# A change to a kernel

A Trainium2 kernel in raw Bass. Each change is traced through the code before it is run; then its result is given, and at the end why.

## The inputs

From the reference program:

~~~python
D_MODEL = 2048
BATCH = 1
SEQ = 256
DEPTH = 2
CHUNK = 64
N_A = max(1, DEPTH // 2)
N_B = DEPTH - N_A
EPS = 1e-6
PLE_DIM = 256
D_FF = 4 * D_MODEL
SSM_EXPAND = 2
D_INNER = SSM_EXPAND * D_MODEL
SSM_HEADDIM = 64
SSM_HEADS = D_INNER // SSM_HEADDIM
SSM_GROUPS = 8
SSM_STATE = 128
CONV_W = 4
GN = SSM_GROUPS * SSM_STATE
CONV_DIM = D_INNER + 2 * GN
IN_PROJ_DIM = D_INNER + CONV_DIM + SSM_HEADS
MLA_HEADS = 16
QK_NOPE = 128
QK_ROPE = 64
QK_HEAD = QK_NOPE + QK_ROPE
V_HEAD = 128
Q_LORA = 512
KV_LORA = 512
ROPE_THETA = 10000.0
Q_BLOCK = 128
kernel_name = 'yoco_mamba2_mla_hybrid'
~~~

The reference program's inputs, by name, type and shape:

~~~text
x: float32 [1, 256, 2048]
p: float32 [2, 1, 256, 256]
positions: int32 [1, 256]
ln_mix: float32 [2, 2048]
ln_mlp: float32 [2, 2048]
mlp_w1: float32 [2, 2048, 8192]
mlp_w2: float32 [2, 8192, 2048]
ple_norm: float32 [2, 2048]
ple_gate_w: float32 [2, 2048, 2048]
ple_proj_w: float32 [2, 256, 2048]
ssm_in_w: float32 [1, 2048, 10304]
ssm_conv_w: float32 [1, 4, 6144]
ssm_conv_b: float32 [1, 6144]
ssm_dt_bias: float32 [1, 64]
ssm_a_log: float32 [1, 64]
ssm_d: float32 [1, 64]
ssm_norm: float32 [1, 4096]
ssm_out_w: float32 [1, 4096, 2048]
kv_in_norm: float32 [2048]
w_dkv: float32 [2048, 512]
ckv_norm: float32 [512]
w_kr: float32 [2048, 64]
w_uk: float32 [512, 2048]
w_uv: float32 [512, 2048]
k_nope_norm: float32 [128]
k_rope_norm: float32 [64]
w_dq: float32 [1, 2048, 512]
cq_norm: float32 [1, 512]
w_uq: float32 [1, 512, 3072]
q_nope_norm: float32 [1, 128]
q_rope_norm: float32 [1, 64]
mla_out_w: float32 [1, 2048, 2048]
~~~

## The kernel

This version passes the check below. Parts that the changes do not touch are left out, as marked.

~~~python
import math
from contextlib import ExitStack
from itertools import chain
import numpy as np
import concourse.bass as bass
from concourse import mybir
F32, F32R, BF16, I32 = mybir.dt.float32, mybir.dt.float32r, mybir.dt.bfloat16, mybir.dt.int32
ALU, ACT, AX = mybir.AluOpType, mybir.ActivationFunctionType, mybir.AxisListType
P = 128
TOK, NT = 256, 2
D = 2048
KT = D // P
D_FF = 4 * D
PLE = 256
EPS = 1e-6
D_INNER, HEADS, HDIM, GROUPS, STATE, CONV_W = 2 * D, 64, 64, 8, 128, 4
# ... lines 17 to 22 left out
MH, NOPE, ROPE, VH, LORA = 16, 128, 64, 128, 512
# ... lines 24 to 27 left out
SCALE = float(QH) ** -0.5
# ... lines 29 to 34 stand in the diff
Q2 = QUAD * QH - 512
# ... lines 36 to 42 stand in the diff
    first = sum(BLOCKS[:r])
# ... lines 44 to 47 left out
V_MIX, V_MLP, V_PLE, V_KVIN, V_CKV, V_CQ, V_KN, V_QN = 0, 32, 64, 96, 112, 116, 120, 121
# ... lines 49 to 52 left out
class Walk:
    def __init__(self, eng):
        self.eng, self.k, self.busy = eng, {}, {}
    def at(self, name, k, div=1):
        return k // div
    def tick(self, name):
        k = self.k.get(name, 0)
        self.k[name] = k + 1
        return k
    def now(self, name, less=0):
        return self.at(name, self.k.get(name, 0) - less)
    def skip(self, name, n=1):
        self.k[name] = self.k.get(name, 0) + n
def trunk_kernel(nc, x, p, positions, ln_mix, ln_mlp, mlp_w1, mlp_w2, ple_norm, ple_gate_w, ple_proj_w,
# ... lines 67 to 70 left out
    with ctx:
        def sb(name, shape, dt=F32):
            return ctx.enter_context(nc.sbuf_tensor(name, shape, dt))
        def sem(name):
            return ctx.enter_context(nc.semaphore(name))
        NH = NT * QUAD
        h = sb("h", [P, NT, D])
        xa_both = sb("xa", [P, KT, 2, TOK], F32R)
        xa = xa_both[:, :, 0], xa_both[:, :, 1]
        ya = sb("ya_hi", [P, KT, TOK], F32R), sb("ya_lo", [P, KT, TOK], F32R)
        raw = sb("raw", [P, RAW, 2, 512])
        w_hi, w_lo = sb("w_hi", [P, SPL, 2, 512], F32R), sb("w_lo", [P, SPL, 2, 512], F32R)
        pt = sb("pt_hi", [P, 2, TOK], F32R), sb("pt_lo", [P, 2, TOK], F32R)
        ident, upper = sb("ident", [P, P]), sb("upper", [P, P])
        identb = sb("identb", [P, P], BF16)
        amask = sb("amask", [P, 3 * P], BF16)
        vt = sb("vt", [P, 4 * P])
# ... lines 88 to 90 left out
        ssq, rstd = sb("ssq", [P, 6, NT, NB]), sb("rstd", [P, 6, NT])
        power, rstd_sq = sb("power", [P, 7, 16]), sb("rstd_sq", [P, 2, NT])
        r_sb, sq_sb, tmp = sb("r_sb", [P, NT, 512]), sb("sq_sb", [P, NT, 512]), sb("tmp", [P, 4, TOK])
# ... lines 94 to 97 left out
        at = [0]
# ... lines 99 to 109 left out
        late = at[0]
# ... lines 111 to 120 left out
        at[0] = 0
        vrows, pos_f, freq = part(4, P), part(NT), part(HALF)
        ang, turns = part(NT, HALF), part(NT, HALF)
        at[0] = late
        pad = [part(NT, HEADS) for _ in range(4)]
        at[0] = 0
        prj, p_sb = part(NT, D), part(NT, PLE)
        at[0] = 0
# ... lines 129 to 137 left out
        kr_tm, krp = part(NT, ROPE), part(NT, P)
        krow_t = prob_t[0:ROPE, 0:TOK]
        ksq = sqf[:, :, 0:512]
# ... lines 141 to 150 stand in the diff
        halves = {"A": acc_a[:, :, :], "B": acc_b[:, :, :], "M": mid_both[:, :, :],
# ... lines 152 to 154 left out
        dt_t = sq_sb[0:HEADS, 0, 0:TOK]
        pairs = lambda v: v[:, :].rearrange("p (a b) -> p a b", a=2)
        first_psum = ((tp[:, 0:2], tp[:, 2:4]), (pairs(mid[0]), pairs(mid[1])),
                      (pairs(bank[0]), pairs(bank[1])), (tp[:, 0:2], tp[:, 2:4]))
# ... lines 159 to 165 stand in the diff
            "used",
# ... lines 167 to 216 left out
            "Tyt",
# ... lines 218 to 223 stand in the diff
            "crs",
# ... lines 225 to 235 left out
            "pe",
# ... lines 237 to 242 stand in the diff
        def c512(start):
            return slice(start, start + 512)
        def row_tiles(weight):
            return weight.rearrange("(r p) n -> p r n", p=P)
        def narrow(v):
            return v.rearrange("p k n -> p (k n)").rearrange("p (k n) -> p k n", n=64)
        @block.sync
        def _(sp):
            w = Walk(sp)
            def load(view, dst=lambda v: v):
# ... lines 253 to 255 left out
                sp.dma_start(dst(raw[:, g % RAW]), view).then_inc(s_raw[g % RAW], 16)
            def unit(weight, cols, r0=0):
                v = row_tiles(weight)
                for k in range(KT // 2):
                    load(v[:, r0 + 2 * k:r0 + 2 * k + 2, cols])
            def out_blocks_in(blocks):
                v = row_tiles(out_w)
                for u, _ in blocks:
                    g, n = divmod(u, NB)
                    for k in range(2):
                        load(v[:, 4 * g + 2 * k:4 * g + 2 * k + 2, c512(512 * n)])
# ... lines 267 to 281 stand in the diff
                         allow_slow_non_contiguous=True).then_inc(S["loads"], 16)
# ... lines 283 to 343 left out
            out_rows(range(4, 12, 2), range(NB))
# ... lines 345 to 350 stand in the diff
            def own(ins):
                ins.then_inc(S["po"], 1)
                w.tick("po")
                pool.wait_ge(S["po"], w.now("po"))
# ... lines 355 to 364 left out
            pool.affine_select(out=ident[:, :], in_=ident[:, :], compare_op=ALU.not_equal, fill=1.0,
                               base=0, pattern=[[-1, P]], channel_multiplier=1).then_inc(S["setup"], 1)
# ... lines 367 to 409 left out
            pool.wait_ge(S["vt"], 2)
# ... lines 411 to 413 left out
            for i in range(GROUPS):
                for b in range(NT):
                    pool.dma_start(dec_all[:, b * GH * P:(b + 1) * GH * P],
                                   cs_dram[b, i * (GH * P):(i + 1) * (GH * P)].partition_broadcast(P))\
# ... lines 418 to 424 stand in the diff
                pool.wait_ge(S["ys"], i + 1)
# ... lines 426 to 442 left out
            root(small[:, 4:6], ROPE, small[:, 10:12]).then_inc(S["crs"], 1)
            for i in range(QUADS):
                pool.wait_ge(S["st"], 2 * i + 1)
                root(small[:, 16:32], None, small[:, 48:64]).then_inc(S["qrs"], 1)
                pool.wait_ge(S["st"], 2 * i + 2)
# ... lines 448 to 458 stand in the diff
            def split(cols=512):
                g = w.tick("G")
                act.wait_ge(s_raw[g % RAW], w.at("G", g, RAW) * 16 + 16)
                if g >= SPL:
# ... lines 463 to 472 stand in the diff
                def job(before):
                    act.wait_ge(S["used"], w.at("G", before + late))
                    for t in range(NT):
                        scale = 1.0 if n is None else rstd[:, n, t:t + 1]
                        last = act.activation(dst(t), acc[pair][t][:, 0:dst(t).free_size()], func, scale=scale)
                    w.tick(signal)
                    last.then_inc(S[signal], 1)
                return job
            def act_hi(dst, src=None, event=None):
                def job(before=None):
                    name = event or "tm"
                    act.wait_ge(S[name], w.at(name, w.tick(name) + 1))
                    w.tick("ahi")
                    act.activation(dst, tmp[:, :, :] if src is None else src, ACT.Copy)\
                        .then_inc(S["ahi"], 1)
                return job
            def squares(src, dst, signal):
                if "junk" in w.busy:
                    name, k = w.busy["junk"]
                    act.wait_ge(S[name], w.at(name, k))
# ... lines 493 to 495 left out
                last.then_inc(S[signal], 1)
            def sums(n, blk, event="hadd"):
                def job(before=None):
                    if event == "hadd":
                        act.wait_ge(S["hadd"], w.at("hadd", w.tick("hadd") + 1))
                    squares(lambda t: h[:, t, c512(512 * blk)], lambda t: ssq[:, n, t, blk:blk + 1], "sums")
# ... lines 502 to 510 stand in the diff
                def job(before):
                    act.wait_ge(S["used"], before + late)
                    src = acc[pair][0][0:HEADS, 0:TOK] if pair else dt_psum
                    act.activation(dst, src, ACT.Copy).then_inc(S["nt"], 1)
                return job
            def rope_sines(before):
# ... lines 517 to 519 left out
            def softplus(before):
# ... lines 521 to 564 left out
            def cb_between(before=None):
                act.wait_ge(S["Tcb"], w.at("Tcb", w.tick("Tcb") + 1))
                w.tick("off")
                act.activation(cbo, tflat[:, P:2 * P], ACT.Copy).then_inc(S["off"], 1)
            def y_sums(before=None):
                act.wait_ge(S["yg"], w.at("yg", w.tick("yg") + 1))
# ... lines 571 to 573 left out
            def conv_jobs(pair, taps, dst):
                return {3: [rows_out(pair)], 5: [conv_first(taps)], 7: [conv_silu(dst)]}
# ... lines 576 to 588 stand in the diff
                if n == 2:
                    weights(None)
# ... lines 591 to 597 stand in the diff
            unit(conv_jobs("B", gcv, xs_t))
            unit({3: [gate_z("A"), decays], 4: [cb_between]})
            unit({0: [y_sums], 3: [rows_out("B", True)], 5: [act_hi(tiles(ya, 0))], 6: [conv_first(gcv)]})
            for r in range(GROUPS - 2):
# ... lines 602 to 607 left out
                else:
                    unit({0: [] if r == 2 else [conv_silu(xs_t)], 3: [gate_z(z_before)]}, halves=6)
                    unit({0: [decays], 2: [cb_between]})
# ... lines 611 to 617 stand in the diff
                n = 1 + 3 * layer
                def middle(j):
                    def second_term(before):
                        act.wait_ge(S["used"], before)
                        for m, half in enumerate((pp[0] + "M", "T" + pp[1])[j % 2]):
                            w.tick("r")
                            act.activation(k_t[:, 2 * m:2 * m + 2], halves[half][:, :, TOK:2 * TOK], ACT.Copy)                                .then_inc(S["r"], 1)
# ... lines 625 to 634 left out
                act.dma_start(p_sb, p[layer, 0].rearrange("(t p) n -> p t n", p=P)).then_inc(S["pin"], 16)
# ... lines 636 to 639 left out
                    unit(jobs)
# ... lines 641 to 647 stand in the diff
                        if layer and j:
                            act.wait_ge(S["hadd"], w.at("hadd", w.tick("hadd") + 1))
                        take_gate(before)
                    return job
# ... lines 652 to 654 left out
                jobs = {m: [own_before(product(m + 1), 4)] for m in range(3)}
# ... lines 656 to 670 stand in the diff
            def take_c(dst, pair, col):
                def job(before):
                    act.wait_ge(S["rs"], 4)
                    if pair:
                        take(dst, pair, "ev", n=3)(before)
                        act.wait_ge(S["ev"], w.now("ev"))
                    else:
                        act.wait_ge(S["Tn"], 2)
                        for t in range(NT):
                            last = act.activation(dst(t), tbank[:, t * ROPE:(t + 1) * ROPE], ACT.Copy,
                                                  scale=rstd[:, 3, t:t + 1])
                        last.then_inc(S["kt"], 1)
# ... lines 683 to 692 stand in the diff
            def squared(dst, src, sums_read):
                act.wait_ge(S["ev"], w.now("ev"))
# ... lines 695 to 720 left out
            def exps(j):
                act.wait_ge(S["mx"], w.tick("mx") + 1)
# ... lines 723 to 729 left out
            def prob_copy():
                act.wait_ge(S["Tpt"], w.tick("Tpt") + 1)
                w.tick("ptc")
# ... lines 733 to 753 stand in the diff
            keys(0, 7)
# ... lines 755 to 863 left out
        def _(dve):
            w = Walk(dve)
            def own(ins):
                ins.then_inc(S["dv"], 1)
                w.tick("dv")
                dve.wait_ge(S["dv"], w.now("dv"))
            def on(event, n=None):
                dve.wait_ge(S[event], w.at(event, w.tick(event) + 1))
            def signal(ins, event):
                w.tick(event)
                ins.then_inc(S[event], 1)
            def rest(cols=512):
                g = w.tick("G")
# ... lines 877 to 886 stand in the diff
                return dst[0][:, 4 * blk:4 * blk + 4], dst[1][:, 4 * blk:4 * blk + 4]
            def lo(dst, src=None):
                def job(before=None):
                    on("ahi")
                    signal(dve.tensor_tensor(dst[1], tmp[:, :, :] if src is None else src,
                                             dst[0].bitcast(F32), ALU.subtract), "act")
                return job
            def gain(col, event="Th"):
                def job(before=None):
                    on(event)
                    g = gng if col is None else vt[:, col:col + 4]
                    signal(dve.tensor_tensor(tmp[:, :, :], tp[:, :, :],
                                             g.unsqueeze(2).to_broadcast([P, 4, TOK]), ALU.mult), "tm")
                return job
# ... lines 901 to 918 left out
            dve.tensor_copy(vt[:, V_MIX:V_MLP], mix_psum[:, 0:V_MLP - V_MIX]).then_inc(S["vt"], 1)
            dve.wait_ge(S["vt"], 1)
            def other_rows(before):
                on("Tv")
                for n, cols in enumerate(V_ROWS):
                    skip = V_MLP if n == 0 else 0
                    last = dve.tensor_copy(vt[:, P * n + skip:P * n + cols], rows_psum[:, P * n + skip:P * n + cols])
                last.then_inc(S["vt"], 1)
                dve.wait_ge(S["vt"], 2)
# ... lines 928 to 934 stand in the diff
                                             g.unsqueeze(2).to_broadcast([P, 2, TOK]), ALU.mult)
# ... lines 936 to 941 stand in the diff
# ... lines 942 to 1044 left out
            def y_norm(before=None):
# ... lines 1046 to 1049 left out
            def y_gain(before=None):
                gain(None, "Tyt")()
            def y_lo(slot):
                return lo(tiles(ya, slot))
# ... lines 1054 to 1068 stand in the diff
            unit({0: [parameters, exponents], 3: [x_dt], 6: [decay_cb]})
            unit({0: [y_gate], 2: [y_norm], 5: [y_gain, y_lo(0)], 7: [conv_taps(gcv, (1,))]})
            for r, blocks in enumerate(OUT_ROUNDS):
                adds = [add(pair, u % NB, 2 * m + 2) for m, (u, pair) in enumerate(blocks)]
                if len(blocks) == 4:
                    late = {0: [conv_taps(gcv, (2,))], 1: [conv_taps(gcv, (3,))]} if r == 0 else {}
# ... lines 1075 to 1077 left out
                else:
                    unit({2: [parameters, exponents], 5: [adds[0]]}, halves=6)
                    unit({0: [x_dt], 1: [before_out(adds[1], 6)], 3: [before_out(adds[2], 6)], 4: [decay_cb],
                          7: [y_gate]})
# ... lines 1082 to 1089 stand in the diff
                def middle(j):
# ... lines 1091 to 1113 left out
            def gates(layer, pp):
                def gated(j):
                    def job(before):
                        on("gs")
                        if j == 0:
                            dve.wait_ge(S["pj"], 4 * layer + 4)
                        own(dve.tensor_tensor(r_sb[:, :, :], r_sb[:, :, :], prj[:, :, c512(512 * j)], ALU.mult))
                        v = h[:, :, c512(512 * j)]
                        signal(dve.tensor_tensor(v, v, r_sb[:, :, :], ALU.add), "hadd")
                    return job
                unit({3: [add_scaled(pp[1], 3, layer)]}, halves=4)
                unit({1: [gain(V_PLE + 16 * layer + 12)], 4: [lo(tiles(xa, 3))]})
# ... lines 1126 to 1144 stand in the diff
                    last = dve.tensor_scalar(v[:, t], v[:, t], small[:, col + t:col + t + 1], None, ALU.mult)
# ... lines 1146 to 1154 stand in the diff
                dve.tensor_tensor(a, v[0], cs, ALU.mult)
# ... lines 1156 to 1165 left out
            def rests(n):
                for _ in range(n):
                    rest(Q2 if w.k["G"] - start in SHORT else 512)
# ... lines 1169 to 1209 left out
            def out_lo(i, j):
                head = slice(i * QUAD + j, i * QUAD + j + 1)
# ... lines 1212 to 1222 stand in the diff
            rests(1)
            own(normalised(kr_tm, 10, 3))
            own(dve.tensor_tensor(kr_tm, kr_tm, bc[:, 4].unsqueeze(1).to_broadcast([P, NT, ROPE]), ALU.mult))
            two = lambda v: (v[:, :, 0:HALF], v[:, :, HALF:ROPE])
# ... lines 1227 to 1234 stand in the diff
            q_scaled()
# ... lines 1236 to 1324 left out
                  3: [gain(V_MLP + 16)], 4: [lo(tiles(xa, 0)), lambda before: out_add("B", 1, 61)],
                  5: [gain(V_MLP + 20)], 6: [lo(tiles(xa, 1)), lambda before: out_add("A", 2, 63)]}, halves=7)
# ... lines 1327 to 1330 left out
        def _(pe):
            w = Walk(pe)
            def hold(banks, event):
                for b in banks:
                    if b in w.busy:
                        name, k = w.busy[b]
                        pe.wait_ge(S[name], w.at(name, k))
                k = w.tick(event) + 1
                for b in banks:
                    w.busy[b] = event, k
            def on(event):
                pe.wait_ge(S[event], w.at(event + "'", w.tick(event + "'") + 1))
# ... lines 1343 to 1357 left out
            def chunk(*args):
                for _ in half_chunk(*args):
                    pass
            def narrow_chunk(x, dst):
                g = w.tick("G")
                pe.wait_ge(S["lo"], g + 1)
                hi, lo_ = narrow(w_hi[:, g % SPL]), narrow(w_lo[:, g % SPL])
                for k in range(KT):
                    pe.matmul(dst, hi[:, k], x[0][:, k], start=k == 0, stop=False)
                    pe.matmul(dst, lo_[:, k], x[0][:, k], start=False, stop=False)
                    mm = pe.matmul(dst, hi[:, k], x[1][:, k], start=False, stop=k == KT - 1)
                mm.then_inc(S["used"], 1)
            def turn_narrow(src, event):
                on("nt")
                hold("T", event)
                for t in range(NT):
                    last = pe.transpose(tbank[:, t * HEADS:(t + 1) * HEADS], src[:, t * P:t * P + P],
                                        ident[0:HEADS, 0:HEADS])
                last.then_inc(S["Tn"], 1)
            def unit(x, pair, event, jobs=None, need=None):
                hold(pair, event)
                for n in range(8):
                    if need and n % 2 == 0:
                        pe.wait_ge(S["act"], w.at("act", need[n // 2]))
                    chunk(x, 2 * n, pair, n == 0, n == 7)
                    for job in (jobs or {}).get(n, ()):
                        job()
            def flip(src, per, n, m):
                for j in range(n):
                    for t in range(m):
                        last = pe.transpose(per(j, t), src(j, t), ident[:, :])
                return last
            def feature(j, t):
                return tp[:, j, t * P:t * P + P]
            def turn_h(blk, updates):
                def job():
                    if updates:
                        pe.wait_ge(S["hadd"], updates)
                    hold("T", "act")
                    flip(lambda j, t: h[:, t, 512 * blk + P * j:512 * blk + P * j + P], feature, 4, NT)\
# ... lines 1398 to 1405 stand in the diff
                src = lambda j, t: h[:, t, 512 * blk + P * j:512 * blk + P * j + P]
# ... lines 1407 to 1424 stand in the diff
                pe.wait_ge(S["dt_a"], 1)
# ... lines 1426 to 1430 left out
            def turn_rows():
                on("xr")
                hold("T", "cv")
                flip(lambda j, t: r_sb[:, t, P * j:P * j + P], feature, 4, NT).then_inc(S["Tc"], 1)
# ... lines 1435 to 1458 left out
            def turn_y():
                on("yn")
                hold("T", "act")
                flip(lambda j, t: sq_sb[:, t, P * j:P * j + P], feature, 4, NT).then_inc(S["Tyt"], 1)
            def out_piece(blocks, jobs):
# ... lines 1464 to 1470 stand in the diff
                        for job in jobs.get(2 * m + k, ()):
                            job()
            pe.wait_ge(S["setup"], 2)
            pe.wait_ge(S["vt"], 2)
# ... lines 1475 to 1497 left out
            def needs(posted):
                return [w.k["act"] - posted + 1 + n for n in range(4)]
            def mlp(layer, pp, turns, posted):
# ... lines 1501 to 1527 left out
                base = 32 + 32 * layer + 12
                up(0, turns, needs(posted))
                for q in range(4):
                    for j in range(1, 4):
                        up(j)
                    done = w.k["act"]
# ... lines 1534 to 1540 left out
                unit(ya, pp[0], "hadd", {1: [turn_h(1, base + 2)], 4: [turn_p]})
# ... lines 1542 to 1560 stand in the diff
                    pe.wait_ge(S["cn"], n + 1)
# ... lines 1562 to 1575 stand in the diff
                    for k in (0, 2):
# ... lines 1577 to 1591 left out
            def fill(n):
                for _ in range(n):
                    next(steps)
# ... lines 1595 to 1638 left out
            def attend(i, plan):
# ... lines 1640 to 1667 left out
                fill(next(plan))
# ... lines 1669 to 1685 stand in the diff
            pe.wait_ge(S["act"], w.k["act"])
# ... lines 1687 to 1697 left out
def kernel(**inputs):
# ... lines 1699 to 1702 left out
    for name in _INS:
        a = np.ascontiguousarray(inputs[name])
        arrays[f"in_{name}"] = a
        args.append(nc.dram_tensor(f"in_{name}", a.shape, mybir.dt.from_np(a.dtype), kind="ExternalInput").ap())
# ... lines 1707 to 1710 left out
~~~

## The check

Each version is built for the chip and then run in the instruction-level simulator with its race detector on. The run must end, and the outputs must be finite and agree with the reference within bounds. A version can fail by a data race, a semaphore race, a deadlock, NaN or inf, wrong values, a read of memory that it has not written, or a refusal by the build. The simulator fills memory that was never written with NaN and refuses most reads of bytes that still belong to an earlier tile. The race detector takes semaphore waits and drains, with what follows from them, as order. Queue order serves between TensorE's matmuls and transposes, except in the row-tile case below; on another engine it does not order a compute instruction's write after an earlier compute instruction's read, whatever the distance. It also counts as data races, when nothing orders them, two engines on one PSUM bank and 32-partition quadrant, reads included; two matmuls from different row tiles of one tiling mode into one bank and quadrant; and two Pool instructions in which different Q7 cores both read or both write the same 16 partitions, the cores being counted from each operand's start partition. A wait on an engine's compute instruction covers its earlier compute instructions. Most reads of SBUF or PSUM bytes last written under another tensor's name are refused, padding included.

## Change 1, to the kernel above

~~~diff
--- before.py
+++ after.py
@@ -29,6 +29,8 @@
 NB = D // 512
 RAW, SPL = 8, 4
 MASKED = -1e30
+RUN_IN = 10, 3, 6
+FIRST_NEED = {0: 1, 1: 2, 2: 3, 4: 4, 6: 5}
 TINY = 1e-30
 CHUNK = 64
 SCRATCH = 9216
@@ -36,7 +38,8 @@
 STAT = 80
 SHORT = {3, 4, 11, 12, 19, 20, 31, 32}
 PI_IN = 3.1415925
-HADDS = 2 * (4 * NB + NB) + (GROUPS + 3) * NB
+HADDS = 2 * (4 * NB + NB) + (GROUPS + 3) * NB + 1
+LAST_PIECES = (0, 0, 512), (1, 0, 512)
 BLOCKS = (4, 4, 3, 3, 3, 3)
 X_PAIR, Z_PAIR = "BBABAB", "AABABA"
 def out_blocks(r):
@@ -141,10 +144,10 @@
         table = [part(NT, HALF) for _ in range(4)]
         acc_a, acc_b = [ctx.enter_context(nc.psum_tensor(f"acc_{n}", [P, 2, 512], F32)) for n in "ab"]
         bank = [acc_a[:, 0], acc_a[:, 1], acc_b[:, 0], acc_b[:, 1]]
-        acc = {"A": bank[0:2], "B": bank[2:4]}
         tp = ctx.enter_context(nc.psum_tensor("tp", [P, 4, TOK], F32))
         mid_both = ctx.enter_context(nc.psum_tensor("mid", [P, 2, 512], F32))
         mid = [mid_both[:, 0], mid_both[:, 1]]
+        acc = {"A": bank[0:2], "B": bank[2:4], "M": mid}
         tflat = tp[:, :, :].rearrange("p a b -> p (a b)")
         ttok = tflat.rearrange("p (t n) -> p t n", t=NT)
         tbank = tflat[:, 0:512]
@@ -159,7 +162,8 @@
         mix_psum, rows_psum, dt_psum = bank[3], mid[0], mid[1][0:HEADS, 0:TOK]
         first_tmp = (tmp[:, :, :], k_t, q_t, tmp[:, :, :])
         s_raw = [sem(f"loaded{n}") for n in range(RAW)]
-        s_x = [sem(f"x_in{n}") for n in range(NB)]
+        s_x0 = [sem(f"x_in0_{n}") for n in range(2)]
+        s_x = [None] + [sem(f"x_in{n}") for n in range(1, NB)]
         S = {n: sem(n) for n in (
             "hi",
             "lo",
@@ -218,6 +222,8 @@
             "outd",
             "pj",
             "gs",
+            "fin",
+            "krw",
             "ev",
             "kt",
             "csq",
@@ -237,6 +243,7 @@
             "pn",
             "Tpt", "ptc",
             "To")}
+        x_in = x[0].rearrange("(t p) n -> p t n", p=P)
         block = ctx.enter_context(nc.Block())
         taps_t = vt[:, V_CONV:V_CONV + 5 * CONV_TILES].rearrange("p (k c) -> p k c", k=CONV_W + 1)
         in_w, out_w = ssm_in_w[0], ssm_out_w[0]
@@ -267,15 +274,13 @@
             first = row_tiles(in_w)
             def first_chunk(k):
                 load(first[:, 2 * k:2 * k + 2, c512(COL_B)])
-            first_chunk(0)
             sp.dma_start(vrows[0:ln_mix.shape[0] * KT, 0], ln_mix.rearrange("l (a b) -> (l a) b", b=P))\
                 .then_inc(S["mix"], 16)
-            sp.wait_ge(s_x[1], 16)
-            first_chunk(1)
-            first_chunk(2)
-            sp.wait_ge(s_x[NB - 1], 16)
-            for k in range(3, KT // 2):
+            for k in range(KT // 2):
                 first_chunk(k)
+                if k in (2, 4):
+                    blk = k // 2 + 1
+                    sp.dma_start(h[:, :, c512(512 * blk)], x_in[:, :, c512(512 * blk)]).then_inc(s_x[blk], 16)
             for n, v in enumerate((ssm_dt_bias[0], ssm_a_log[0], ssm_d[0], q_rope_norm[0], k_rope_norm)):
                 sp.dma_start(bc[:, n], v.partition_broadcast(P)).then_inc(S["loads"], 16)
             sp.dma_start(pos_i[:, :], positions[0].rearrange("(t p) -> p t", p=P),
@@ -345,6 +350,16 @@
             out_rows(range(12, 16, 2), range(NB))
             mlp(1)
             gates(1)
+            o = out[0].rearrange("(t p) n -> p t n", p=P)
+            done = HADDS - NB
+            for n in range(NB - 1):
+                sp.wait_ge(S["hadd"], done + n)
+                sp.dma_start(o[:, :, c512(512 * n)], h[:, :, c512(512 * n)]).then_inc(S["outd"], 16)
+            for n, (t, a, b) in enumerate(LAST_PIECES):
+                cols = slice(D - 512 + a, D - 512 + b)
+                sp.wait_ge(S["hadd"], done + NB - 1 + n)
+                sp.dma_start(o[:, t, cols], h[:, t, cols]).then_inc(S["outd"], 16)
+            sp.wait_ge(S["outd"], 16 * (NB + 1))
         @block.gpsimd
         def _(pool):
             w = Walk(pool)
@@ -418,7 +433,7 @@
                         .then_inc(S["csb"], 16)
                 pool.wait_ge(S["cv"], i + 4)
                 pool.tensor_copy(gcv, taps_t[:, :, 4 * i:4 * i + 4]).then_inc(S["gc"], 1)
-                pool.wait_ge(S["tm"], i + NB)
+                pool.wait_ge(S["tm"], i + NB + 1)
                 pool.tensor_copy(bg, bct[:, :, i:i + 1, :].rearrange("p a o t -> p (a o) t"))
                 pool.tensor_copy(hqg, hq[:, :, i * GH:(i + 1) * GH])
                 pool.tensor_copy(gng, vt[:, V_SSM + 4 * i:V_SSM + 4 * i + 4]).then_inc(S["gp"], 1)
@@ -448,11 +463,6 @@
                 root(small[:, 32:40], NOPE, small[:, 64:72]).then_inc(S["qrs"], 1)
             for n in (4, 5):
                 stream_root(n)
-            o = out[0].rearrange("(t p) n -> p t n", p=P)
-            for n in range(NB):
-                pool.wait_ge(S["hadd"], HADDS - NB + 1 + n)
-                pool.dma_start(o[:, :, c512(512 * n)], h[:, :, c512(512 * n)]).then_inc(S["outd"], 16)
-            pool.wait_ge(S["outd"], 16 * NB)
         @block.scalar
         def _(act):
             w = Walk(act)
@@ -463,10 +473,21 @@
                     act.wait_ge(S["used"], w.at("G", g - SPL + 1))
                 act.activation(w_hi[:, g % SPL, :, 0:cols], raw[:, g % RAW, :, 0:cols], ACT.Copy)\
                     .then_inc(S["hi"], 1)
-            def unit(jobs=None, halves=8, cols=512):
+            def split_gained(col):
+                g = w.tick("G")
+                act.wait_ge(s_raw[g % RAW], w.at("G", g, RAW) * 16 + 16)
+                act.wait_ge(S["used"], w.at("G", g - SPL + 1))
+                for k in range(2):
+                    last = act.activation(w_hi[:, g % SPL, k], raw[:, g % RAW, k], ACT.Copy,
+                                          scale=vt[:, col + k:col + k + 1])
+                last.then_inc(S["hi"], 1)
+            def unit(jobs=None, halves=8, cols=512, gains=None):
                 before = w.k.get("G", 0)
                 for n in range(halves):
-                    split(cols)
+                    if gains is None:
+                        split(cols)
+                    else:
+                        split_gained(gains + 2 * n)
                     for job in (jobs or {}).get(n, ()):
                         job(before)
             def take(dst, pair, signal, func=ACT.Copy, n=None, late=0, root=None):
@@ -502,9 +523,10 @@
                 return job
             def tiles(dst, blk):
                 return dst[0][:, 4 * blk:4 * blk + 4]
-            x_in = x[0].rearrange("(t p) n -> p t n", p=P)
-            for blk in range(NB):
-                act.dma_start(h[:, :, c512(512 * blk)], x_in[:, :, c512(512 * blk)]).then_inc(s_x[blk], 16)
+            for m in range(2):
+                cols = slice(TOK * m, TOK * m + TOK)
+                act.dma_start(h[:, :, cols], x_in[:, :, cols]).then_inc(s_x0[m], 16)
+            act.dma_start(h[:, :, c512(512)], x_in[:, :, c512(512)]).then_inc(s_x[1], 16)
             act.wait_ge(S["warm"], 1)
             act.activation(junk[:, 0, 0:16], power[:, 0], ACT.Copy)
             def take_narrow(dst, pair, late=1):
@@ -576,13 +598,16 @@
             static = taps_t[:, :, D_INNER // P:]
             def x_sums(blk):
                 def job(before=None):
-                    act.wait_ge(s_x[blk], 16)
+                    for arrived in s_x0 if blk == 0 else (s_x[blk],):
+                        act.wait_ge(arrived, 16)
                     sums(0, blk, None)()
                 return job
             def first_hi(blk):
                 return act_hi(tiles(xa, blk), first_tmp[blk])
-            unit({0: [first_hi(0), x_sums(0)], 1: [first_hi(1), x_sums(1), first_hi(2)], 2: [first_hi(3), x_sums(2)],
-                  3: [x_sums(3)], 7: [rope_sines]})
+            def half_hi(m):
+                return act_hi(xa[0][:, 2 * m:2 * m + 2], tmp[:, 2 * m:2 * m + 2])
+            unit({0: [half_hi(0)], 1: [half_hi(1), x_sums(0)], 2: [first_hi(1), x_sums(1)], 3: [first_hi(2)],
+                  4: [x_sums(2), first_hi(3)], 5: [x_sums(3)], 7: [rope_sines]})
             split()
             act.wait_ge(S["rs"], 1)
             for n in range(4):
@@ -591,7 +616,10 @@
                 jobs = conv_jobs("BA"[n % 2], static[:, :, 4 * n:4 * n + 4],
                                  bct[:, n // 2, 4 * (n % 2):4 * (n % 2) + 4])
                 if n == 0:
-                    jobs = {2: [take_narrow(dt_t, None, 0)], 3: jobs[3], 5: [softplus], 6: jobs[5], 7: jobs[7]}
+                    late_silu = jobs[7]
+                    jobs = {2: [take_narrow(dt_t, None, 0)], 3: jobs[3], 5: [softplus], 6: jobs[5]}
+                if n == 1:
+                    jobs[2] = late_silu
                 if n == 2:
                     jobs[4] = [cumulative_out]
                 unit(jobs)
@@ -611,7 +639,7 @@
                     unit({0: [y_sums], 3: [act_hi(tiles(ya, (r + 1) % 2))], 4: [rows_out(X_PAIR[r], True)],
                           7: [conv_first(gcv)]})
             unit({0: [conv_silu(xs_t)], 3: [gate_z("A")], 6: [decays]})
-            unit({0: [cb_between], 6: [y_sums]})
+            unit({0: [cb_between], 5: [y_sums]})
             w.skip("hadd", 4 * (GROUPS - 1))
             unit({0: [act_hi(tiles(ya, 1))], 7: [sums(1, 0), act_hi(tiles(xa, 0))]})
             def mlp(layer, pp, first):
@@ -641,7 +669,7 @@
             def gates(layer, pp):
                 n = 2 + 3 * layer
                 def product(j):
-                    return take(lambda t: prj[:, t, c512(512 * j)], pp[j % 2], "pj", late=j + 1)
+                    return take(lambda t: prj[:, t, c512(512 * j)], (pp[0], "M", pp[1], "M")[j], "pj", late=j + 1)
                 def gate(j):
                     take_gate = take(lambda t: r_sb[:, t], pp[j % 2], "gs", ACT.Sigmoid, n)
                     def job(before):
@@ -656,15 +684,22 @@
                 jobs[3] = [sums(n, 3), act_hi(tiles(xa, 3))]
                 unit(jobs)
                 act.wait_ge(S["rs"], n + 1)
+                if layer == 0:
+                    w.skip("Th", 3 * NB + 1)
                 for j in range(3):
                     jobs = {3: [gate(j)]}
                     if layer == 0:
-                        jobs[6] = [sums(n + 1, j), act_hi(tiles(ya, j))]
+                        jobs[6] = [sums(n + 1, j), act_hi(tiles(ya, j), tp[:, :, :], "Th")]
                     unit(jobs)
                 if layer == 0:
-                    unit({3: [gate(3)], 6: [sums(n + 1, 3), act_hi(tiles(ya, 3))]})
+                    unit({3: [gate(3)], 6: [sums(n + 1, 3), act_hi(tiles(ya, 3), tp[:, :, :], "Th")]},
+                         gains=V_MIX + 16)
                 else:
-                    gate(3)(w.k["G"])
+                    act.wait_ge(S["hadd"], w.at("hadd", w.tick("hadd") + 1))
+                    for m, (t, a, b) in enumerate(LAST_PIECES):
+                        act.wait_ge(S["fin"], m + 1)
+                        act.activation(r_sb[:, t, a:b], acc[pp[1]][t][:, a:b], ACT.Sigmoid, scale=rstd[:, n, t:t + 1])\
+                            .then_inc(S["gs"], 1)
             mlp(0, "BA", {1: [sums(1, 1), act_hi(tiles(xa, 1))], 3: [sums(1, 2), act_hi(tiles(xa, 2))],
                           5: [sums(1, 3), act_hi(tiles(xa, 3))]})
             gates(0, "BA")
@@ -683,10 +718,9 @@
                         act.wait_ge(S["kt"], 1)
                     squares(dst, lambda t: small[:, col + t:col + t + 1], "csq")
                 return job
-            unit({0: [act_hi(tiles(xa, 0))], 2: [act_hi(tiles(xa, 1))],
-                  3: [take_c(lambda t: r_sb[:, t], "B", 0)],
-                  4: [act_hi(tiles(xa, 2))], 6: [act_hi(tiles(xa, 3))]})
+            unit({3: [take_c(lambda t: r_sb[:, t], "B", 0)], 7: [act_hi(tiles(xa, 0))]}, gains=V_KVIN)
             start = w.k["G"]
+            act.wait_ge(S["krw"], 1)
             def splits(n):
                 for _ in range(n):
                     split(Q2 if w.k["G"] - start in SHORT else 512)
@@ -733,21 +767,21 @@
                 act.activation(prob_t, tflat[:, 0:3 * P], ACT.Copy).then_inc(S["ptc"], 1)
             def out_hi(i, j):
                 act_hi(ya[0][:, i * QUAD + j:i * QUAD + j + 1], tflat[:, 512:512 + TOK], "To")()
-            act_hi(tiles(ya, 3))()
-            splits(2)
+            splits(3)
             take_c(lambda t: sq_sb[:, t], "A", 2)(start)
-            splits(2)
+            splits(1)
             act.activation(small[:, 95:96], ident[:, 0:1], ACT.Exp)
             take_narrow(krow_t, "B", 1)(start)
             splits(1)
+            take_c(lambda t: kr_tm[:, t], None, 4)(start)
+            splits(1)
             act_hi(tiles(xa, 1))()
-            take_c(lambda t: kr_tm[:, t], None, 4)(start)
-            splits(1)
             q_first(0, "A", 3)
-            splits(2)
+            splits(1)
             q_second(0, "B", 5)
             splits(1)
             q_squares(0)
+            splits(1)
             act.wait_ge(S["Tkr"], 1)
             act.activation(kr_t, tflat[:, 0:TOK], ACT.Copy).then_inc(S["krt"], 1)
             splits(1)
@@ -877,10 +911,20 @@
                 dve.wait_ge(S["hi"], w.at("G", g + 1))
                 dve.tensor_tensor(w_lo[:, g % SPL, :, 0:cols], raw[:, g % RAW, :, 0:cols],
                                   w_hi[:, g % SPL, :, 0:cols].bitcast(F32), ALU.subtract).then_inc(S["lo"], 1)
-            def unit(jobs=None, halves=8, cols=512):
+            def rest_gained(col):
+                g = w.tick("G")
+                dve.wait_ge(S["hi"], w.at("G", g + 1))
+                for k in range(2):
+                    last = dve.scalar_tensor_tensor(w_lo[:, g % SPL, k], raw[:, g % RAW, k], vt[:, col + k:col + k + 1],
+                                                    w_hi[:, g % SPL, k].bitcast(F32), ALU.mult, ALU.subtract)
+                last.then_inc(S["lo"], 1)
+            def unit(jobs=None, halves=8, cols=512, gains=None):
                 before = w.k.get("G", 0)
                 for n in range(halves):
-                    rest(cols)
+                    if gains is None:
+                        rest(cols)
+                    else:
+                        rest_gained(gains + 2 * n)
                     for job in (jobs or {}).get(n, ()):
                         job(before)
             def tiles(dst, blk):
@@ -928,7 +972,7 @@
             def first_gain(blk):
                 on("Th")
                 if blk == NB - 1:
-                    dve.wait_ge(S["act"], 1)
+                    dve.wait_ge(S["act"], 2)
                 for m, psum in enumerate(first_psum[blk]):
                     g = vt[:, V_MIX + 4 * blk + 2 * m:V_MIX + 4 * blk + 2 * m + 2]
                     last = dve.tensor_tensor(first_tmp[blk][:, 2 * m:2 * m + 2], psum,
@@ -936,6 +980,14 @@
                 signal(last, "tm")
             def first_lo(blk):
                 lo(tiles(xa, blk), first_tmp[blk])()
+            def half_gain(m):
+                on("Th")
+                g = vt[:, V_MIX + 2 * m:V_MIX + 2 * m + 2]
+                signal(dve.tensor_tensor(tmp[:, 2 * m:2 * m + 2], first_psum[0][m],
+                                         g.unsqueeze(2).to_broadcast([P, 2, TOK]), ALU.mult), "tm")
+            def half_lo(m):
+                cut = slice(2 * m, 2 * m + 2)
+                lo((xa[0][:, cut], xa[1][:, cut]), tmp[:, cut])()
             def blocks(*steps):
                 return lambda before: [step(blk) for step, blk in steps]
             def rope_angles(before):
@@ -1054,15 +1106,19 @@
             def before_out(job, back=8):
                 return lambda before: job(before - back)
             static = taps_t[:, :, D_INNER // P:]
-            unit({0: [blocks((first_gain, 0), (first_gain, 1), (first_lo, 0), (first_gain, 2))],
-                  1: [blocks((first_lo, 1), (first_gain, 3), (first_lo, 2))],
-                  2: [blocks((first_lo, 3))], 4: [other_rows], 6: [rope_angles]})
+            half_gain(0)
+            unit({0: [blocks((half_lo, 0), (half_gain, 1))], 1: [blocks((half_lo, 1), (first_gain, 1))],
+                  2: [blocks((first_lo, 1), (first_gain, 2))], 3: [blocks((first_lo, 2))],
+                  4: [blocks((first_gain, 3))], 5: [blocks((first_lo, 3)), other_rows], 6: [rope_angles]})
             rest()
             for n in range(4):
-                jobs = {6: [conv_taps(static[:, :, 4 * n:4 * n + 4], (1, 2, 3))]}
+                taps = static[:, :, 4 * n:4 * n + 4]
+                jobs = {6: [conv_taps(taps, (1, 2, 3))]}
                 if n == 0:
-                    jobs = {3: [dt_row], 5: [dt_log], 7: jobs[6]}
+                    late_taps = [conv_taps(taps, (2,))], [conv_taps(taps, (3,))]
+                    jobs = {3: [dt_row], 5: [dt_log], 7: [conv_taps(taps, (1,))]}
                 if n == 1:
+                    jobs[0], jobs[1] = late_taps
                     jobs[2] = [dt_sums]
                 unit(jobs)
             unit({6: [conv_taps(gcv, (1, 2, 3))]})
@@ -1082,8 +1138,8 @@
                     unit({1: [y_norm], 3: [y_gain], 4: [y_lo((r + 1) % 2)], 7: [conv_taps(gcv, (1, 2, 3))]})
             adds = [[add(pair, u % NB, 2 * m + 2) for m, (u, pair) in enumerate(blocks)] for blocks in OUT_TAIL]
             unit({2: [parameters, exponents], 5: [adds[0][0]], 6: [x_dt], 7: [adds[0][1]]})
-            unit({1: [before_out(adds[0][2])], 2: [decay_cb], 3: [before_out(adds[0][3])], 5: [y_gate, adds[1][0]],
-                  7: [y_norm, adds[1][1], y_gain]})
+            unit({1: [before_out(adds[0][2])], 2: [decay_cb], 3: [before_out(adds[0][3])], 4: [y_gate],
+                  5: [adds[1][0]], 6: [y_norm], 7: [adds[1][1], y_gain]})
             unit({0: [y_lo(1)], 1: [before_out(adds[1][2])], 3: [before_out(adds[1][3])],
                   5: [adds[2][0]], 7: [gain(V_MLP), adds[2][1]]})
             def mlp(layer, pp, first):
@@ -1126,19 +1182,22 @@
                 for j in range(3):
                     jobs = {3: [gated(j)]}
                     if layer == 0:
-                        jobs[6] = [gain(V_MIX + 16 + 4 * j)]
-                        jobs[7] = [lo(tiles(ya, j))]
+                        jobs[7] = [lo(tiles(ya, j), tp[:, :, :])]
                     unit(jobs)
                 if layer == 0:
-                    unit({3: [gated(3)], 6: [gain(V_MIX + 16 + 12)], 7: [lo(tiles(ya, 3))]})
+                    w.skip("Th", NB)
+                    unit({3: [gated(3)], 7: [lo(tiles(ya, 3), tp[:, :, :])]}, gains=V_MIX + 16)
                 else:
-                    gated(3)(None)
+                    for t, a, b in LAST_PIECES:
+                        on("gs")
+                        cols = slice(D - 512 + a, D - 512 + b)
+                        own(dve.tensor_tensor(r_sb[:, t, a:b], r_sb[:, t, a:b], prj[:, t, cols], ALU.mult))
+                        signal(dve.tensor_tensor(h[:, t, cols], h[:, t, cols], r_sb[:, t, a:b], ALU.add), "hadd")
             add_out = lambda n: before_out(add("BA"[n % 2], n, 2 * n + 2))
             mlp(0, "BA", {0: [lo(tiles(xa, 0))], 1: [add_out(2), gain(V_MLP + 4), add_out(3)], 2: [lo(tiles(xa, 1))],
                           3: [gain(V_MLP + 8)], 4: [lo(tiles(xa, 2))],
                           5: [gain(V_MLP + 12)], 6: [lo(tiles(xa, 3))]})
             gates(0, "BA")
-            kv = lambda j: gain(V_KVIN + 4 * j)
             def normalised(v, col, n):
                 dve.wait_ge(S["crs"], n)
                 for t in range(NT):
@@ -1146,9 +1205,13 @@
                 return last
             def normal_cq(before):
                 normalised(r_sb, 6, 1).then_inc(S["cn"], 1)
-            jobs = {n: [kv(n // 2) if n % 2 == 0 else lo(tiles(xa, n // 2))] for n in range(8)}
-            jobs[4].append(normal_cq)
-            unit(jobs)
+            def gained_kr(before):
+                g = before + 8
+                dve.wait_ge(s_raw[g % RAW], w.at("G", g, RAW) * 16 + 16)
+                v = narrow(raw[:, g % RAW])
+                dve.tensor_tensor(v, v, vt[:, V_KVIN:V_KVIN + KT].unsqueeze(2).to_broadcast([P, KT, ROPE]),
+                                  ALU.mult).then_inc(S["krw"], 1)
+            unit({4: [normal_cq], 6: [gain(V_CQ)], 7: [lo(tiles(xa, 0)), gained_kr]}, gains=V_KVIN)
             start = w.k["G"]
             dve.wait_ge(S["rope"], 1)
             def rotate(dst, v, cs, sn, a, b):
@@ -1212,11 +1275,9 @@
                 lo((ya[0][:, head], ya[1][:, head]), tflat[:, 512:512 + TOK].unsqueeze(1))()
             def out_add(pair, blk, chunks):
                 add(pair, blk, chunks)(start)
-            gain(V_CQ)()
-            rests(1)
-            lo(tiles(ya, 3))()
             rests(3)
             normalised(sq_sb, 8, 2).then_inc(S["cn"], 1)
+            rests(2)
             gain(V_CKV)()
             rests(1)
             lo(tiles(xa, 1))()
@@ -1227,8 +1288,9 @@
             pad_a, pad_b = prob[0][:, 0:NT * HALF], prob[0][:, NT * HALF:2 * NT * HALF]
             pad_a, pad_b = (v.rearrange("p (a b) -> p a b", a=NT) for v in (pad_a, pad_b))
             rotate(two(krp), two(kr_tm), cos[:, :, :], sin[:, :, :], pad_a, pad_b).then_inc(S["cn"], 1)
-            rests(3)
+            rests(1)
             q_sums()
+            rests(1)
             dve.wait_ge(S["rope_g"], 1)
             q_rotated()
             rests(1)
@@ -1398,8 +1460,17 @@
                         .then_inc(S["Th"], 1)
                 return job
             pe.wait_ge(S["setup"], 1)
+            def run_in(n):
+                for _ in range(n):
+                    pe.transpose(bank[2][:, 0:P], ident[:, :], ident[:, :])
+            run_in(RUN_IN[0])
             pe.wait_ge(S["mix"], 16)
             pe.transpose(mix_psum[:, 0:V_MLP], vrows[0:V_MLP, 0], ident[0:V_MLP, 0:V_MLP]).then_inc(S["Tv"], 1)
+            def turn_first_x(m):
+                pe.wait_ge(s_x0[m], 16)
+                w.skip("act")
+                flip(lambda j, t: h[:, t, TOK * m + P * j:TOK * m + P * j + P],
+                     lambda j, t: first_psum[0][m][:, j, t * P:t * P + P], 2, NT).then_inc(S["Th"], 1)
             def turn_x(blk):
                 pe.wait_ge(s_x[blk], 16)
                 w.skip("act")
@@ -1407,18 +1478,42 @@
                 dst = lambda j, t: first_psum[blk][j // 2][:, j % 2, t * P:t * P + P]
                 flip(src, dst, 4, NT).then_inc(S["Th"], 1)
             def turn_last_x():
-                pe.wait_ge(S["tm"], 1)
+                pe.wait_ge(S["tm"], 2)
                 turn_x(NB - 1)
-                w.busy["T"] = "act", NB
+                w.busy["T"] = "act", NB + 1
             def turn_rows_of_weights():
-                pe.wait_ge(S["tm"], 2)
+                pe.wait_ge(S["tm"], 3)
                 pe.wait_ge(S["vec"], 16 * 11)
                 for n, cols in enumerate(V_ROWS):
                     last = pe.transpose(rows_psum[:, n * P:n * P + cols], vrows[0:cols, n], ident[0:cols, 0:cols])
                 last.then_inc(S["Tv"], 1)
-            for blk in range(NB - 1):
-                turn_x(blk)
-            unit(xa, "B", "xr", {0: [turn_last_x], 2: [turn_rows_of_weights]}, range(1, NB + 1))
+            for m in range(2):
+                turn_first_x(m)
+                run_in(RUN_IN[1 + m])
+            hold("B", "xr")
+            def first_products(n, x, weights, first, last):
+                for k in range(2):
+                    for t in range(NT):
+                        mm = pe.matmul(acc["B"][t][:, :], x[:, 2 * n + k, t * P:t * P + P], weights[:, n % SPL, k],
+                                       start=first and k == 0, stop=last and k == 1)
+                return mm
+            for n in range(8):
+                g = w.tick("G")
+                pe.wait_ge(S["hi"], g + 1)
+                if n in FIRST_NEED:
+                    pe.wait_ge(S["ahi"], FIRST_NEED[n])
+                first_products(n, xa[0], w_hi, n == 0, False)
+                pe.wait_ge(S["lo"], g + 1)
+                first_products(n, xa[0], w_lo, False, False)
+                if n in FIRST_NEED:
+                    pe.wait_ge(S["act"], FIRST_NEED[n])
+                first_products(n, xa[1], w_hi, False, n == 7).then_inc(S["used"], 1)
+                if n < 2:
+                    turn_x(1 + n)
+                elif n == 2:
+                    turn_last_x()
+                elif n == 3:
+                    turn_rows_of_weights()
             narrow_chunk(xa, dt_psum)
             w.skip("nt")
             def cumulative():
@@ -1464,7 +1559,7 @@
                 for m, (u, pair) in enumerate(blocks):
                     g, n = divmod(u, NB)
                     if n == 0:
-                        pe.wait_ge(S["act"], NB + 1 + g)
+                        pe.wait_ge(S["act"], NB + 2 + g)
                     hold(pair, "hadd")
                     for k in range(2):
                         chunk(ya, 4 * (g % 2) + 2 * k, pair, k == 0, k == 1)
@@ -1542,19 +1637,35 @@
                 unit(ya, pp[1], "hadd", {1: [turn_h(2, base + 3)]})
                 c = w.k["act"]
                 pe.wait_ge(S["act"], c - 1)
-                for n in range(NB):
-                    hold(pp[n % 2], "pj")
-                    chunk(pt, 0, pp[n % 2], True, True)
+                for n, pair in enumerate((pp[0], "M", pp[1], "M")):
+                    hold(pair, "pj")
+                    chunk(pt, 0, pair, True, True)
                     if n == 1:
                         turn_h(3, base + 4)()
                 jobs = lambda n, slot: {slot: [turn_h(n, base + 5 + n)]} if layer == 0 else {}
                 unit(xa, pp[0], "gs", None, [c - 3, c - 2, c, c + 1])
-                for n in range(3):
+                for n in range(2 + (layer == 0)):
                     unit(xa, pp[(n + 1) % 2], "gs", jobs(n, 3))
+                if layer:
+                    hold(pp[1], "gs")
+                    for n in range(6):
+                        chunk(xa, 2 * n, pp[1], n == 0, False)
+                    g = w.k["G"]
+                    pe.wait_ge(S["lo"], g + 2)
+                    for t, a, b in LAST_PIECES:
+                        rows, dst = slice(t * P, t * P + P), acc[pp[1]][t][:, a:b]
+                        for k in range(4):
+                            xh, xl = xa[0][:, 12 + k, rows], xa[1][:, 12 + k, rows]
+                            slot = (g + k // 2) % SPL
+                            wh, wl = w_hi[:, slot, k % 2, a:b], w_lo[:, slot, k % 2, a:b]
+                            pe.matmul(dst, xh, wh, start=False, stop=False)
+                            pe.matmul(dst, xh, wl, start=False, stop=False)
+                            mm = pe.matmul(dst, xl, wh, start=False, stop=k == 3)
+                        mm.then_inc(S["fin"], 1)
                 w.skip("hadd", NB)
                 return base
             base = mlp(0, "BA", {0: [turn_h(2, 31)], 2: [turn_h(3, 32)]}, 2)
-            unit(ya, "B", "ev", {3: [turn_h(3, base + 8)], 5: [turn_h(0, 0)], 7: [turn_h(1, 0)]}, needs(3))
+            unit(ya, "B", "ev", {3: [turn_h(3, base + 8)]}, needs(3))
             def turn_c(n):
                 def job():
                     src = (r_sb, sq_sb)[n]
@@ -1562,14 +1673,14 @@
                     hold("T", "act")
                     flip(lambda j, t: src[:, t, P * j:P * j + P], feature, 4, NT).then_inc(S["Th"], 1)
                 return job
-            unit(xa, "A", "ev", {1: [turn_h(2, 0)], 3: [turn_h(3, 0)], 5: [turn_c(0)]}, needs(2))
+            unit(ya, "A", "ev", {2: [turn_c(0)]})
             act_heads = w.k["act"] + 1
             ev_heads = w.k["ev"]
             def q_heads():
                 for pair, cols in (("A", 512), ("B", Q2)):
                     hold(pair, "ev")
                     for k in (0, 2):
-                        yield from half_chunk(ya, 12 + k, pair, k == 0, k == 2, cols)
+                        yield from half_chunk(xa, k, pair, k == 0, k == 2, cols)
             def kv_heads():
                 for pair in "AB":
                     hold(pair, "ev")
@@ -1669,17 +1780,18 @@
                 weigh(i, 3)
                 fill(next(plan))
             hold("B", "nt")
-            narrow_chunk(xa, acc["B"][0][0:HEADS, 0:TOK])
+            narrow_chunk(ya, acc["B"][0][0:HEADS, 0:TOK])
+            fill(2)
+            turn_narrow(krow_t, "kt")
+            fill(1)
             turn_c(1)()
             w.busy["U"] = w.busy["T"]
-            fill(1)
-            turn_narrow(krow_t, "kt")
-            fill(9)
+            fill(7)
             turn_kr()
-            fill(5)
+            fill(7)
             attend(0, (1, 2, 1, 1, 1, 1, 1, 1, 1, 1, 1, 1, 1, 1, 1))
             attend(1, (1, 2, 2, 1, 2, 1, 2, 1, 2, 1, 2, 1, 2, 2, 2))
-            attend(2, (1, 2, 2, 1, 2, 1, 2, 1, 2, 1, 2, 1, 2, 2, 2))
+            attend(2, (1, 2, 2, 1, 2, 1, 2, 1, 2, 1, 2, 1, 1, 1, 2))
             attend(3, (2, 2, 2, 2, 2, 2, 2, 2, 2, 2, 2, 2, 2, 2, 2))
             fill(3)
             w.busy["T"] = w.busy["U"]
~~~

### Trace

1. Hunks in order.
 - Constants: `RUN_IN`, `FIRST_NEED`, `LAST_PIECES`; `HADDS` grows by 1.
 - `acc["M"] = mid`; semaphores `s_x0`, `fin`, `krw`.
 - Sync: blocks 2 and 3 of `x` load here, and the output DMAs move here from Pool.
 - Pool: the `tm` wait grows by 1.
 - Scalar: `split_gained`, halved first block, `act_hi` straight from `tp` on `Th`, last gate in two pieces, attention entry reordered.
 - Conv tail of the first static unit and the last `y_gate`/`y_norm` steps shift slots.
 - Vector: `rest_gained`, `half_gain`, `half_lo`, `gained_kr`, reordered `rests`.
 - TensorE: warm-up transposes into `bank[2]`, hand-written first unit, products on `M`, split last unit, `ya` as KV input, `xa` block 0 as query input, new `fill` plan.

2. Start-up, first trips. PE posts `Th`=1 and 2 from `turn_first_x`, into `tp[:, 0:2]` and `tp[:, 2:4]`. Each is 2×256×4 = 2 KiB, one bank, so Vector's read of half 0 does not share a bank with the transposes of half 1. Vector does `half_gain(0)` (`tm`=1), chunk 0's `rest`, `half_lo(0)` on `ahi`=1, `half_gain(1)` (`tm`=2). Scalar does split 0, `half_hi(0)` on `tm` 1, split 1, `half_hi(1)` on `tm` 2. PE chunk 0 needs `hi` 1, `ahi` 1, `lo` 1, `act` 1: all reachable. It then posts `Th` 3 by `turn_x(1)`.

3. Does the middle of that unit cycle? Chunk 1 needs `ahi`/`act` 2 and then posts `Th` 4. Chunk 2 needs 3: Vector's `first_gain(1)` gives `tm` 3 after `Th` 3, Scalar's `first_hi(1)` follows split 2, and `first_lo(1)` follows `rest` 2. Then `turn_last_x` waits `tm` 2, so both gains have left `tp`, and posts `Th` 5. `turn_rows_of_weights` waits `tm` 3, so `mid` has been read. Chunk 4 needs 4 from `first_lo(2)` at Vector slot 3. Chunk 6 needs 5: `first_gain(3)` at slot 4, `first_hi(3)` at Scalar slot 4, `first_lo(3)` at slot 5. Scalar split 4 needs only `used` 1. The unit ends.

4. `tmp` is rewritten by `first_gain(3)`. Scalar's reads are covered because `half_lo` waited `ahi` 2; Vector's own reads are covered by `dve.wait_ge(S["act"], 2)`. The warm-up transposes write `bank[2]`, and nobody reads what they write; `mix_psum` is `bank[3]`. The first matmuls carry `start` at `n == 0, k == 0` in each bank. By the Trainium skill's PSUM page `first_mm` clears the bits of the written zone, so the warm-up leaves no residue.

5. Load order. Blocks 0 (halves) and 1 come on Scalar's queue, 2 and 3 on sync's. Each DMA has its own semaphore, which avoids the DMA page's warning about two transfers sharing one. `x_sums(0)` waits both halves. The eight first chunks fit `RAW` = 8.

6. Absolute counts. One extra `tm`, `act` and `Th`: Pool's `i + NB + 1`, PE's `NB + 2 + g` and `"act", NB + 1` follow. Scalar's first use of `Th` skips `3 * NB + 1` = 13: 5 for the input, 4 for `V_MLP`, 4 for `V_PLE`. The mix turns are then 14 to 17. Vector skips `NB` and `gain(V_CQ)` takes 18. These agree.

7. Products on `M`. PE holds pp[0], M, pp[1], M under `pj`; Scalar takes `(pp[0], "M", pp[1], "M")[j]`. The second hold of M waits `pj` of product 1, and pp[1] waits the `hadd` of the unit before. Reader and writer thus alternate in order. The body of `half_chunk` is left out; `acc` now has the key it can index.

8. Folded gains. Tile `2n+k` uses `vt` column `gains + 2n + k`, both in `V_MIX + 16` and `V_KVIN`. Vector forms `raw*g - hi`, legal with `[P,1]` scalars and SBUF inputs on full partitions. `ya` now holds ungained `h`, so both units can share it. `act_hi` reads `tp` on `Th`, then `lo` reads it after `ahi`: no simultaneous bank use, and the next `hold("T")` waits `act`.

9. `gained_kr` writes `raw` slot `before + 8` in place, 16×64 = 1024 elements, after the `s_raw` wait. Scalar waits `krw` 1 before its split. Vector's own later `rest` waits the `hi` that follows that, so the write is ordered before the read.

10. KV unit. PE stops after chunk 2 in `turn_c(0)` for `cn` 1. Scalar reaches `take_c` after split 3, needing of PE only the earlier unit's `used`. Vector's `rest` 4 needs split 4, which needs `used` 1. `normal_cq` follows, PE goes on, and split 7 (needing `used` 4) follows. `lo(tiles(xa, 0))` and `gained_kr` end the unit.

11. Suspicion: `fill(2)` now precedes `turn_c(1)`, whose hold formerly waited for the query `lo`. Does `q_heads` read `xa` block 0 too early? `narrow_chunk(ya)` waits `lo` of a `rest` that Vector issues after `lo(tiles(xa, 0))`. A wait on an engine's compute instruction covers its earlier compute instructions, and that `lo` had itself waited `ahi`. Both halves are ordered. Whether any buffer aliases `xa` block 0 during attention lies in left-out lines.

12. Attention entry. Scalar splits indices 0–2, takes A, splits 3, takes narrow B, splits 4 (needs `used` start+1), then waits `Tn` 2. PE gives `Tn` after `fill(2)`. Steps are half chunks, since ten full chunks before `turn_kr` would outrun the nine splits. Split 5 needs `used` start+2, given by that fill. `turn_c(1)` needs `cn` 2, which Vector posts after `rests(3)`; its hold waits `kt`, already posted by Scalar's third `take_c`. Scalar still makes nine splits before `Tkr`, and Vector's sum is unchanged (1+3+1+3 against 3+2+1+1+1). `fill` grows from 15 to 17 and `attend(2)`'s plan falls from 24 to 22, so the steps total the same.

13. Last unit. PE runs six chunks, waits `lo` g+2, then finishes t=0 and t=1 with one `fin` each. Scalar reads bank t=0 while PE writes t=1: different banks. Chunk totals match: 8 + 16 + 8 on PE, 8 + 24 on Scalar. Old `r_sb` reads are covered by the `hadd` wait; `own` orders multiply before add.

14. Output. `done` = new `HADDS` − 4 equals the old first wait; the last two waits are `done + 3` and `done + 4` = `HADDS`. Five DMAs give `outd` 80 = 16 × 5, awaited as a total.

15. Conv and tail. The first unit's taps 2 and 3 run at slots 0 and 1 of the next, its silu at Scalar slot 2, before `rows_out` at 3 and Vector's `dt_sums` at 2. No cycle appears between the printed engines. `y_gate` at 4 precedes `y_sums` at 5 and `y_norm` at 6. The PE slot that makes `y` there is left out, so this move is the least closed one.

16. Weighing: no fault found. The riskiest new access is `q_heads` reading `xa` block 0, closed by `pe.wait_ge(S["lo"], g + 1)` in `narrow_chunk`. The residual risk is the left-out PE slots of the tail and aliases of `xa`. The forecast is a pass.

Verdict before the run: it passes the check (chance of passing: 76 in 100).

### Result

The version passed the check.

## Why change 1 passed

A near version failed with a data race:

~~~text
PsumBankConflict: PSUM bank conflict (core 0): Activation READ(tp) and the earlier PE WRITE(tp) both use PSUM bank 4, partitions 0-31, and nothing orders them: the earlier instruction is PE instruction #7023 and engine Activation is only synchronized with PE instructions through #7007.
Prior Instruction I-16823 :  PE Matmult out=[dt.float32@tp_set+384:[[1024, 128], [1, 128]]] in=[dt.float32@ident_set:[[128, 128], [1, 128]], dt.float32@h_set+2176:[[4096, 128], [1, 128]]] start_tensor_calc=True stop_tensor_calc=True is_transpose=True tile_size=(128, 128) tile_position=(0, 0) 
[cut]
~~~

From that version to this one:

~~~diff
--- before.py
+++ after.py
@@ -686,5 +686,5 @@
                 act.wait_ge(S["rs"], n + 1)
                 if layer == 0:
-                    w.skip("Th", 3 * NB)
+                    w.skip("Th", 3 * NB + 1)
                 for j in range(3):
                     jobs = {3: [gate(j)]}
~~~

The easiest place to break is Scalar's new direct read of `tp`: `act_hi(tiles(ya, j), tp[:, :, :], "Th")`. Scalar never counted `Th` before, so `w.skip("Th", 3 * NB + 1)` must equal TensorE's earlier posts. `turn_first_x` posts twice and `turn_x` three times for the input, making 5; the turns gained by `V_MLP` and `V_PLE` add 4 each, making 13. Scalar therefore waits for 14, the first mix turn.

The near version skips `3 * NB`, which is 12. Its first wait is for 13, already met by the last PLE turn, so Scalar may read `tp` while TensorE transposes. The message fits. The write at `tp_set+384` is j = 1, t = 1. It reads `h_set+2176`, which is 2048 + 128, the same j and t of block 0. Activation is synchronized with PE only through #7007, while the write is #7023. That the pair is `turn_h` of block 0 in layer 0 against that first `act_hi` is likely; the message prints the write's instruction in full and names the read only as `Activation READ(tp)`.

The deciding rule comes from the message and the check: two engines on one PSUM bank and quadrant need an order between them. The PSUM page of the Trainium skill says the same and gives `PSUM_COLLISION`. The near version's harm on a chip was not run.

The trace in hindsight. Step 6 decided it: 5 + 4 + 4 = 13, so the mix turns are 14 to 17 and `gain(V_CQ)` takes 18; the recount agrees. Recounts also agree for `fill` (15 to 17), the `attend(2)` plan (24 to 22), nine splits, and `outd` 80. Step 12's half-chunk reading rests on the left-out body of `half_chunk`. Step 15 rests on left-out TensorE slots, and its order between Scalar's silu and Vector's `dt_sums` is not shown by a printed wait. Step 7 leaves `half_chunk` open and step 11 leaves aliases of `xa` open; the pass settles these doubts for the simulator only. Step 16 ranked `xa` block 0 as riskiest, while the near version broke at step 6's count.

To carry over. When a change splits one semaphore post into two, or gives an engine its first wait on an existing semaphore, recount every post before that wait and compare the sum with the hand-set skip. One too few lets the wait pass on the previous post.
